# A change to a kernel

A Trainium2 kernel in Tile. Each change is traced through the code before it is run; then its result is given, and at the end why.

## The reference

~~~python
import jax, jax.numpy as jnp
from jax import lax
import numpy as np
D_MODEL = 1024
BATCH = 1
SEQ = 2048
DEPTH = 1
GLA_HEADS = 4
GLA_WIDTH = 512
GLA_DV = GLA_WIDTH // GLA_HEADS
GLA_DK = GLA_DV // 2
GLA_KEY = GLA_HEADS * GLA_DK
GATE_RANK = 16
GATE_NORMALIZER = 16.0
GLA_CHUNK = 64
SG_GROUPS = 4
SG_WIDTH = 512
SG_CH = SG_WIDTH // SG_GROUPS
SG_CHUNK = 128
MIX_WIDTH = GLA_WIDTH + SG_WIDTH
D_FF = -(-8 * D_MODEL // (3 * 256)) * 256
NORM_EPS = 1e-5
W_Q = GLA_KEY
W_K = GLA_KEY
W_V = GLA_WIDTH
W_GLR = GATE_RANK
W_GOUT = GLA_WIDTH
W_SU = SG_WIDTH
W_SV = SG_WIDTH
IN_COLS = W_Q + W_K + W_V + W_GLR + W_GOUT + W_SU + W_SV
SPLITS = (W_Q,
          W_Q + W_K,
          W_Q + W_K + W_V,
          W_Q + W_K + W_V + W_GLR,
          W_Q + W_K + W_V + W_GLR + W_GOUT,
          W_Q + W_K + W_V + W_GLR + W_GOUT + W_SU)
kernel_name = "gla_sgu_parallel_hybrid_block"
def rms_norm(x, w):
    xf = x.astype(jnp.float32)
    y = xf * lax.rsqrt(jnp.mean(xf * xf, axis=-1, keepdims=True) + NORM_EPS)
    return (y * w.astype(jnp.float32)).astype(x.dtype)
def layer_norm(x, w, b):
    xf = x.astype(jnp.float32)
    mu = jnp.mean(xf, axis=-1, keepdims=True)
    var = jnp.mean(jnp.square(xf - mu), axis=-1, keepdims=True)
    y = (xf - mu) * lax.rsqrt(var + NORM_EPS)
    return (y * w.astype(jnp.float32) + b.astype(jnp.float32)).astype(x.dtype)
def gla_chunked(q, k, v, log_a):
    B, T, H, DK = q.shape
    DV = v.shape[-1]
    C = GLA_CHUNK
    N = T // C
    def blk(t):
        return t.reshape(B, N, C, H, t.shape[-1])
    q, k, v, log_a = blk(q), blk(k), blk(v), blk(log_a)
    b = jnp.cumsum(log_a, axis=2)
    b_last = b[:, :, -1:]
    q_dec = q * jnp.exp(b)
    k_inv = k * jnp.exp(-b)
    k_end = k * jnp.exp(b_last - b)
    scores = jnp.einsum('bnihd,bnjhd->bnhij', q_dec, k_inv)
    causal = jnp.tril(jnp.ones((C, C), dtype=bool))
    scores = jnp.where(causal, scores, jnp.zeros((), scores.dtype))
    o_intra = jnp.einsum('bnhij,bnjhe->bnihe', scores, v)
    u = jnp.einsum('bnjhd,bnjhe->nbhde', k_end, v)
    decay = jnp.moveaxis(jnp.exp(b_last[:, :, 0]), 1, 0)
    def step(state, inp):
        d, un = inp
        return d[..., None] * state + un, state
    s0 = jnp.zeros((B, H, DK, DV), q.dtype)
    _, s_prev = lax.scan(step, s0, (decay, u))
    o_inter = jnp.einsum('bnihd,nbhde->bnihe', q_dec, s_prev)
    return (o_intra + o_inter).reshape(B, T, H, DV)
def spatial_gate(u, v, ln_w, ln_b, w_s, b_s):
    B, T, G, Cc = v.shape
    N = T // SG_CHUNK
    v = layer_norm(v, ln_w, ln_b).reshape(B, N, SG_CHUNK, G, Cc)
    causal = jnp.tril(jnp.ones((SG_CHUNK, SG_CHUNK), dtype=bool))
    w = jnp.where(causal, w_s, jnp.zeros((), w_s.dtype))
    mixed = jnp.einsum('gts,bnsgc->bntgc', w, v) + jnp.transpose(b_s)[None, None, :, :, None]
    return u * mixed.reshape(B, T, G, Cc)
def setup_inputs(seed: int = 0) -> dict:
    key = jax.random.key(seed)
    ks = jax.random.split(key, 20)
    f32 = jnp.float32
    def nrm(k, shape, scale):
        return jax.random.normal(k, shape, f32) * scale
    return {
        "x": jax.random.normal(ks[0], (BATCH, SEQ, D_MODEL), f32),
        "norm1_w": 1.0 + nrm(ks[1], (DEPTH, D_MODEL), 0.02),
        "w_in": nrm(ks[2], (DEPTH, D_MODEL, IN_COLS), D_MODEL ** -0.5),
        "w_gate_up": nrm(ks[3], (DEPTH, GATE_RANK, GLA_KEY), GATE_RANK ** -0.5),
        "b_gate_up": nrm(ks[4], (DEPTH, GLA_KEY), 0.1),
        "gla_norm_w": 1.0 + nrm(ks[5], (DEPTH, GLA_DV), 0.02),
        "sg_ln_w": 1.0 + nrm(ks[6], (DEPTH, SG_GROUPS, SG_CH), 0.02),
        "sg_ln_b": nrm(ks[7], (DEPTH, SG_GROUPS, SG_CH), 0.02),
        "sg_w_s": nrm(ks[8], (DEPTH, SG_GROUPS, SG_CHUNK, SG_CHUNK), SG_CHUNK ** -0.5),
        "sg_b_s": 1.0 + nrm(ks[9], (DEPTH, SG_GROUPS, SG_CHUNK), 0.02),
        "w_out": nrm(ks[10], (DEPTH, MIX_WIDTH, D_MODEL), MIX_WIDTH ** -0.5),
        "norm2_w": 1.0 + nrm(ks[11], (DEPTH, D_MODEL), 0.02),
        "w_ffn_gate": nrm(ks[12], (DEPTH, D_MODEL, D_FF), D_MODEL ** -0.5),
        "w_ffn_up": nrm(ks[13], (DEPTH, D_MODEL, D_FF), D_MODEL ** -0.5),
        "w_ffn_down": nrm(ks[14], (DEPTH, D_FF, D_MODEL), D_FF ** -0.5),
        "final_norm_w": 1.0 + nrm(ks[15], (D_MODEL,), 0.02),
    }
def reference(x, norm1_w, w_in, w_gate_up, b_gate_up, gla_norm_w, sg_ln_w, sg_ln_b,
              sg_w_s, sg_b_s, w_out, norm2_w, w_ffn_gate, w_ffn_up, w_ffn_down,
              final_norm_w):
    B, T, _ = x.shape
    f32 = jnp.float32
    h = x
    for l in range(DEPTH):
        n = rms_norm(h, norm1_w[l])
        z = jnp.einsum('btd,dc->btc', n, w_in[l])
        q, k, v, g_lr, g_out, su, sv = jnp.split(z, SPLITS, axis=-1)
        qh = q.reshape(B, T, GLA_HEADS, GLA_DK).astype(f32) * (GLA_DK ** -0.5)
        kh = k.reshape(B, T, GLA_HEADS, GLA_DK).astype(f32)
        vh = v.reshape(B, T, GLA_HEADS, GLA_DV).astype(f32)
        gk = jnp.einsum('btr,rk->btk', g_lr, w_gate_up[l]) + b_gate_up[l]
        log_a = (jax.nn.log_sigmoid(gk.astype(f32)) / GATE_NORMALIZER).reshape(B, T, GLA_HEADS, GLA_DK)
        o = gla_chunked(qh, kh, vh, log_a)
        o = rms_norm(o, gla_norm_w[l]) * jax.nn.silu(g_out.reshape(B, T, GLA_HEADS, GLA_DV).astype(f32))
        o_gla = o.reshape(B, T, GLA_WIDTH).astype(x.dtype)
        su = jax.nn.gelu(su, approximate=False).reshape(B, T, SG_GROUPS, SG_CH)
        sv = jax.nn.gelu(sv, approximate=False).reshape(B, T, SG_GROUPS, SG_CH)
        o_sg = spatial_gate(su, sv, sg_ln_w[l], sg_ln_b[l], sg_w_s[l], sg_b_s[l]).reshape(B, T, SG_WIDTH)
        mix = jnp.concatenate([o_gla, o_sg], axis=-1)
        h = h + jnp.einsum('btc,cd->btd', mix, w_out[l])
        n2 = rms_norm(h, norm2_w[l])
        a = jnp.einsum('btd,df->btf', n2, w_ffn_gate[l])
        bu = jnp.einsum('btd,df->btf', n2, w_ffn_up[l])
        h = h + jnp.einsum('btf,fd->btd', jax.nn.silu(a) * bu, w_ffn_down[l])
    return rms_norm(h, final_norm_w)
_first_inputs = setup_inputs
def setup_inputs(seed=0):
    import zlib
    import numpy as np
    out = dict(_first_inputs(seed))
    spreads = {}
    factors = {'b_gate_up': 3.391,
     'gla_norm_w': 6.367,
     'sg_ln_w': 8.0,
     'sg_ln_b': 8.0,
     'sg_b_s': 7.039,
     'norm2_w': 4.461,
     'final_norm_w': 2.863}
    for name, (base, spread) in spreads.items():
        noise = np.random.default_rng([zlib.crc32(name.encode()), seed]).standard_normal(out[name].shape)
        drawn = base * np.exp(spread * noise) if base else spread * noise
        out[name] = __import__('jax').numpy.asarray(drawn.astype(out[name].dtype))
    for name, factor in factors.items():
        out[name] = (out[name] * factor).astype(out[name].dtype)
    return out
_narrow_inputs = setup_inputs
def setup_inputs(seed=0):
    out = dict(_narrow_inputs(seed))
    wider = {'gla_norm_w': 3.64, 'sg_ln_w': 4.49, 'sg_ln_b': 4.52, 'sg_b_s': 3.78, 'final_norm_w': 3.22}
    for name, times in wider.items():
        mean = out[name].mean()
        out[name] = (mean + times * (out[name] - mean)).astype(out[name].dtype)
    return out
_drawn_inputs = setup_inputs
def setup_inputs(seed=0):
    import zlib
    import numpy as np
    out = dict(_drawn_inputs(seed))
    spreads = {}
    factors = {}
    for name, (base, spread) in spreads.items():
        noise = np.random.default_rng([zlib.crc32(name.encode()), seed]).standard_normal(out[name].shape)
        drawn = base * np.exp(spread * noise) if base else spread * noise
        out[name] = __import__('jax').numpy.asarray(drawn.astype(out[name].dtype))
    for name, factor in factors.items():
        out[name] = (out[name] * factor).astype(out[name].dtype)
    return out
~~~

## The kernel

This version passes the check below. Lines that stand in the diff are not repeated here, as marked.

~~~python
from contextlib import ExitStack
import concourse.bass as bass
import concourse.tile as tile
from concourse import mybir
from concourse.masks import make_identity
from concourse._compat import with_exitstack
F32 = mybir.dt.float32
F32R = mybir.dt.float32r
I32 = mybir.dt.int32
BF16 = mybir.dt.bfloat16
AF = mybir.ActivationFunctionType
ALU = mybir.AluOpType
P = 128
D = 1024
T = 2048
NB = 512
TT = NB // P
KD = D // P
HEADS = 4
DK = 64
DV = 128
RANK = 16
# ... lines 23 to 29 stand in the diff
def hybrid_block(ctx, tc, x, norm1_w, w_in, w_gate_up, b_gate_up, gla_norm_w, sg_ln_w, sg_ln_b,
                 sg_w_s, sg_b_s, w_out, norm2_w, w_ffn_gate, w_ffn_up, w_ffn_down, final_norm_w, out):
    nc = tc.nc
# ... lines 33 to 43 stand in the diff
    def ps():
# ... lines 45 to 110 stand in the diff
    def load_w(srcs, a, b):
        raw = view(rawp, F32, "raw", a, b)
        o = 0
        for s in srcs:
            nc.sync.dma_start(raw[:, :, o:o + s.shape[2]], s)
            o += s.shape[2]
# ... lines 117 to 124 stand in the diff
        nc.tensor.matmul(o, lhsT=lh, rhs=rl, start=False, stop=False)
        nc.tensor.matmul(o, lhsT=lh, rhs=rh, start=False, stop=last)
    def rsq(dst, ss, n, k):
        nc.vector.tensor_scalar(dst, ss, 1.0 / n, EPS, ALU.mult, ALU.add)
        nc.gpsimd.tensor_tensor(dst, dst, half[:, :k], ALU.pow)
    def row_rstd(src):
        junk = tp.tile([P, D], BF16, name="junk", tag="tp")
        st = sm.tile([P, 2], F32, name="st")
        nc.scalar.activation(junk, src, AF.Square, accum_out=st[:, 0:1])
        rsq(st[:, 1:2], st[:, 0:1], D, 1)
# ... lines 135 to 353 stand in the diff
def kernel(**inputs):
    import numpy as _np
    import concourse.bacc as _bacc
    import concourse.tile as _tile
    from concourse import mybir as _mybir
    from concourse.bass_utils import run_bass_kernel_spmd as _run
    nc = _bacc.Bacc("TRN2", target_bir_lowering=False, num_devices=1)
    arrays, args = {}, []
    for name in _INS:
        a = _np.ascontiguousarray(inputs[name])
        arrays[f"in_{name}_dram"] = a
        args.append(nc.dram_tensor(f"in_{name}_dram", a.shape, _mybir.dt.from_np(a.dtype), kind="ExternalInput").ap())
    for i, (shape, dtype) in enumerate(_OUTS):
        dt = _mybir.dt.from_np(_np.dtype(dtype))
        args.append(nc.dram_tensor(f"out_{i}_dram", shape, dt, kind="ExternalOutput").ap())
    with _tile.TileContext(nc) as tc:
        hybrid_block(tc, *args)
    r = _run(nc, [arrays], core_ids=[0])
    got = tuple(r.results[0][f"out_{i}_dram"] for i in range(len(_OUTS)))
    return got[0]
~~~

## The check

Each version is built for the chip and then run in the instruction-level simulator with its race detector on. The run must end, and the outputs must be finite and agree with the reference within bounds. A version can fail by a data race, a semaphore race, a deadlock, NaN or inf, wrong values, a read of memory that it has not written, or a refusal by the build. The simulator fills memory that was never written with NaN and refuses most reads of bytes that still belong to an earlier tile. Tile gives a tile its slot at its first write; tiles of one tag take their slots in the order in which the code first writes them, while other ready work may be reordered; a deadlock over slots is found when the kernel is built.

## Change 1, to the kernel above

~~~diff
--- before.py
+++ after.py
@@ -23,7 +23,7 @@
 CH = 64
 DFF = 2816
 NF = DFF // P
-FH = NF // 2
+FCH = (8, 8, 6)
 EPS = 1e-5
 C_V, C_GLR, C_GOUT, C_SU, C_SV = 512, 1024, 1040, 1552, 2064
 @with_exitstack
@@ -33,11 +33,10 @@
     x2, o2 = x[0], out[0]
     w_in, w_out, w_g, w_u, w_d = w_in[0], w_out[0], w_ffn_gate[0], w_ffn_up[0], w_ffn_down[0]
     const = ctx.enter_context(tc.tile_pool(name="const", bufs=1))
-    big = ctx.enter_context(tc.tile_pool(name="big", bufs=11))
-    xp = ctx.enter_context(tc.tile_pool(name="xp", bufs=4))
-    gp = ctx.enter_context(tc.tile_pool(name="gp", bufs=1))
-    rawp = ctx.enter_context(tc.tile_pool(name="rawp", bufs=3))
+    big = ctx.enter_context(tc.tile_pool(name="big", bufs=14))
+    rawp = ctx.enter_context(tc.tile_pool(name="rawp", bufs=2))
     wp = ctx.enter_context(tc.tile_pool(name="wp", bufs=4))
+    xsp = ctx.enter_context(tc.tile_pool(name="xsp", bufs=2))
     tp = ctx.enter_context(tc.tile_pool(name="tp", bufs=5))
     sm = ctx.enter_context(tc.tile_pool(name="sm", bufs=4))
     psp = ctx.enter_context(tc.tile_pool(name="psp", bufs=8, space=bass.MemoryType.PSUM))
@@ -45,66 +44,33 @@
         return psp.tile([P, 512], F32, name="ps", tag="ps")
     def bigt(dt, name):
         return big.tile([P, 4, 512], dt, name=name, tag="big")
+    def tpt(name, dt=F32):
+        return tp.tile([P, 512], dt, name=name, tag="tp")
     def f32(ap):
         return ap.bitcast(F32)
+    bg = []
+    def tick():
+        for g in list(bg):
+            if next(g, bg) is bg:
+                bg.remove(g)
+    def finish(g):
+        while g in bg:
+            if next(g, bg) is bg:
+                bg.remove(g)
+    def start(g):
+        bg.append(g)
+        return g
+    half = const.tile([P, 4], F32, name="half")
+    nc.vector.memset(half, -0.5)
     ident = const.tile([P, P], F32, name="ident")
     make_identity(nc, ident)
-    NV = 8 + 8 + 2 + 4
-    vecs = const.tile([NV, P], F32, name="vecs")
-    nc.sync.dma_start(vecs[0:8], norm1_w.rearrange("o (t p) -> (o t) p", p=P))
-    nc.sync.dma_start(vecs[8:16], norm2_w.rearrange("o (t p) -> (o t) p", p=P))
-    nc.sync.dma_start(vecs[16:18], b_gate_up.rearrange("o (t p) -> (o t) p", p=P))
-    nc.sync.dma_start(vecs[18:22], sg_ln_w[0])
-    pv = ps()
-    nc.tensor.transpose(pv[:, :NV], vecs, ident[:NV, :NV])
-    cols = const.tile([P, NV], F32, name="cols")
-    nc.vector.tensor_copy(cols, pv[:, :NV])
-    n1c, n2c, bgc, lnwc = cols[:, 0:8], cols[:, 8:16], cols[:, 16:18], cols[:, 18:22]
-    fw = const.tile([P, D], F32, name="fw")
-    nc.sync.dma_start(fw, final_norm_w.partition_broadcast(P))
-    gnw = const.tile([P, DV], F32, name="gnw")
-    nc.sync.dma_start(gnw, gla_norm_w[0].partition_broadcast(P))
-    wup = const.tile([RANK, 2 * P], F32, name="wup")
-    nc.sync.dma_start(wup, w_gate_up[0])
-    half = const.tile([P, 4], F32, name="half")
-    nc.vector.memset(half, -0.5)
-    zeros = const.tile([P, P], F32, name="zeros")
-    nc.vector.memset(zeros, 0.0)
-    carry = const.tile([P, NB // CH, CH], F32, name="carry")
-    nc.vector.memset(carry, 1.0)
-    nc.vector.memset(carry[:, :, 0:1], 0.0)
-    ones = const.tile([P, P], F32, name="ones")
-    nc.vector.memset(ones, 1.0)
-    keep = const.tile([P, P], F32, name="keep")
-    nc.gpsimd.affine_select(keep, ones, [[1, P]], ALU.is_ge, 0.0, base=0, channel_multiplier=-1)
-    nc.vector.memset(keep[0:CH, CH:P], 0.0)
-    keep_i = keep.bitcast(I32)
-    wsT = const.tile([P, 4, P], F32, name="wsT")
-    sgb = const.tile([P, 4, P], F32, name="sgb")
-    lnb_bc = tp.tile([P, 4, P], F32, name="lnb_bc", tag="tp")
-    bs_bc = tp.tile([1, 4, P], F32, name="bs_bc", tag="tp")
-    nc.sync.dma_start(lnb_bc, sg_ln_b[0].partition_broadcast(P))
-    nc.sync.dma_start(bs_bc, sg_b_s[0].unsqueeze(0))
-    for g in range(4):
-        wraw = tp.tile([P, 512], F32, name="wraw", tag="tp")
-        nc.sync.dma_start(wraw[:, :P], sg_w_s[0, g])
-        nc.gpsimd.affine_select(wraw[:, P:2 * P], wraw[:, :P], [[-1, P]], ALU.is_ge, 0.0, base=0, channel_multiplier=1)
-        pw = ps()
-        nc.tensor.transpose(pw[:, :P], wraw[:, P:2 * P], ident)
-        nc.vector.tensor_copy(wsT[:, g, :], pw[:, :P])
-        pb = ps()
-        nc.tensor.matmul(pb[:, :P], lhsT=lnb_bc[:, g, :], rhs=wsT[:, g, :], start=True, stop=False)
-        nc.tensor.matmul(pb[:, :P], lhsT=ones[0:1, :], rhs=bs_bc[:, g, :], start=False, stop=True)
-        nc.vector.tensor_copy(sgb[:, g, :], pb[:, :P])
-    state = const.tile([P, 2, DV], F32, name="state0")
-    nc.vector.memset(state, 0.0)
-    def split(hi, lo, src, scale=None):
-        if scale is None:
-            nc.scalar.copy(hi, src)
-            nc.vector.tensor_tensor(lo, src, f32(hi), ALU.subtract)
-        else:
-            nc.scalar.activation(hi, src, AF.Copy, scale=scale)
-            nc.vector.scalar_tensor_tensor(lo, src, scale, f32(hi), ALU.mult, ALU.subtract)
+    def row_const(w, n, name):
+        t = const.tile([P, n], F32, name=name)
+        nc.sync.dma_start(t, w.partition_broadcast(P))
+        return t
+    def split(hi, lo, src):
+        nc.scalar.copy(hi, src)
+        nc.vector.tensor_tensor(lo, src, f32(hi), ALU.subtract)
     def view(pool, dt, name, a, b):
         t = pool.tile([P, 1024], dt, name=name, tag=name)
         return t[:, :a * b].rearrange("p (a b) -> p a b", b=b)
@@ -117,8 +83,6 @@
         hi, lo = view(wp, F32R, "whi", a, b), view(wp, F32R, "wlo", a, b)
         split(hi, lo, raw)
         return hi, lo
-    def stat_w(w, c0):
-        return load_w([w[:, c0:c0 + P].rearrange("(k p) c -> p k c", p=P)], KD, P)
     def mm3(o, l, r, first, last):
         (lh, ll), (rh, rl) = l, r
         nc.tensor.matmul(o, lhsT=ll, rhs=rh, start=first, stop=False)
@@ -135,219 +99,369 @@
         return st[:, 1:2]
     class Act:
         def __init__(self, nk, name):
+            self.nk = nk
             n = (nk + 3) // 4
             self.hi = [bigt(F32R, f"{name}h{i}") for i in range(n)]
             self.lo = [bigt(F32R, f"{name}l{i}") for i in range(n)]
         def __call__(self, k, a=0, b=NB):
             return self.hi[k // 4][:, k % 4, a:b], self.lo[k // 4][:, k % 4, a:b]
-    def norm_T(xs_src, wcol, name):
-        xs = [bigt(F32, f"{name}xs{i}") for i in range(2)]
-        xv = [xs[t // 2].rearrange("p a b -> p (a b)")[:, (t % 2) * D:(t % 2 + 1) * D] for t in range(TT)]
+        def put(self, i, t, src):
+            s = slice(t * P, (t + 1) * P)
+            split(self.hi[i][:, :, s], self.lo[i][:, :, s], src.rearrange("p (a b) -> p a b", b=P))
+    def row_tiles(u):
+        return [u[t // 2].rearrange("p a b -> p (a b)")[:, (t % 2) * D:(t % 2 + 1) * D] for t in range(TT)]
+    def norm_prep(src, w):
+        xs = xsp.tile([P, D], F32, name="xs")
+        nc.vector.scalar_tensor_tensor(xs, src, row_rstd(src), w, ALU.mult, ALU.mult)
+        return xs
+    def norm_put(res, t, xs):
+        for i in range(2):
+            pt = ps()
+            for k in range(4):
+                nc.tensor.transpose(pt[:, k * P:(k + 1) * P], xs[:, (4 * i + k) * P:(4 * i + k + 1) * P], ident)
+            res.put(i, t, pt)
+    def dma_x(blk):
+        hx = row_tiles([bigt(F32, f"hx{i}") for i in range(2)])
         for t in range(TT):
-            r = row_rstd(xs_src[t])
-            nc.vector.tensor_scalar(xv[t], xs_src[t], r, None, ALU.mult)
-        res = Act(KD, name)
-        for k in range(KD):
-            pt = ps()
+            r = blk * NB + t * P
+            nc.sync.dma_start(hx[t], x2[r:r + P, :])
+        return hx
+    def norm1(hx, nT):
+        xs = norm_prep(hx[0], n1w)
+        for t in range(TT):
+            nxt = norm_prep(hx[t + 1], n1w) if t + 1 < TT else None
+            yield
+            norm_put(nT, t, xs)
+            xs = nxt
+    def tok_group(w, col_list, act, ks=2, order=None, outer=False, done=None, before=None):
+        n = sum(c for _, c in col_list)
+        order = order or list(range(0, act.nk, ks))
+        acc = [None] * TT
+        def load(k0):
+            kk = min(ks, act.nk - k0)
+            return load_w([w[k0 * P:(k0 + kk) * P, c0:c0 + c].rearrange("(k p) c -> p k c", p=P) for c0, c in col_list], kk, n)
+        def products(t, k0, hi, lo):
+            if acc[t] is None:
+                acc[t] = ps()
+            for j in range(hi.shape[1]):
+                mm3(acc[t][:, :n], act(k0 + j, t * P, (t + 1) * P), (hi[:, j, :], lo[:, j, :]),
+                    k0 == order[0] and j == 0, k0 == order[-1] and j == hi.shape[1] - 1)
+        if outer:
+            ws = [load(k0) for k0 in order]
             for t in range(TT):
-                nc.tensor.transpose(pt[:, t * P:(t + 1) * P], xv[t][:, k * P:(k + 1) * P], ident)
-            h, l = res(k)
-            split(h, l, pt, scale=wcol[:, k:k + 1])
-        return res
+                for k0, (hi, lo) in zip(order, ws):
+                    products(t, k0, hi, lo)
+                done(t, acc[t])
+                tick()
+        else:
+            for k0 in order:
+                if before and k0 in before:
+                    finish(before[k0])
+                hi, lo = load(k0)
+                for t in range(TT):
+                    products(t, k0, hi, lo)
+                    if k0 == order[-1]:
+                        done(t, acc[t])
+                tick()
+    def col_load(w, c0):
+        return [load_w([w[k0 * P:(k0 + 4) * P, c0:c0 + 2 * P].rearrange("(k p) c -> p k c", p=P)], 4, 2 * P) for k0 in (0, 4)]
+    def col_pair(ws, act, a=0, b=NB):
+        acc = [ps(), ps()]
+        for i, (hi, lo) in enumerate(ws):
+            for k in range(4):
+                for c in range(2):
+                    cs = slice(c * P, (c + 1) * P)
+                    mm3(acc[c][:, :b - a], (hi[:, k, cs], lo[:, k, cs]), act(4 * i + k, a, b), i + k == 0, i == 1 and k == 3)
+            tick()
+        return acc
+    hx = dma_x(0)
+    n1w = row_const(norm1_w[0], D, "n1w")
+    nT = Act(KD, "nT")
+    for _ in norm1(hx, nT):
+        pass
+    n2w = row_const(norm2_w[0], D, "n2w")
+    fw = row_const(final_norm_w, D, "fw")
+    gnw = row_const(gla_norm_w[0], DV, "gnw")
+    carry = const.tile([P, NB // CH, CH], F32, name="carry")
+    nc.vector.memset(carry, 1.0)
+    nc.vector.memset(carry[:, :, 0:1], 0.0)
+    ones = const.tile([P, P], F32, name="ones")
+    nc.vector.memset(ones, 1.0)
+    keep = const.tile([P, P], F32, name="keep")
+    nc.gpsimd.affine_select(keep, ones, [[1, P]], ALU.is_ge, 0.0, base=0, channel_multiplier=-1)
+    nc.vector.memset(keep[0:CH, CH:P], 0.0)
+    keep_i = keep.bitcast(I32)
+    state = const.tile([P, 2, DV], F32, name="state0")
+    nc.vector.memset(state, 0.0)
+    LR = 96
+    wup = const.tile([LR, 2 * P], F32R, name="wup")
+    glr = const.tile([P, 2, LR], F32, name="glr")
+    nc.gpsimd.memset(glr, 0.0)
+    wsT = const.tile([P, 4, P], F32, name="wsT")
+    sgb = const.tile([P, 4, P], F32, name="sgb")
+    cols = const.tile([P, 6], F32, name="cols")
+    bgc, lnwc = cols[:, 0:2], cols[:, 2:6]
+    def constants():
+        wraw = tpt("wupraw")
+        nc.gpsimd.memset(wraw[:LR, :2 * P], 0.0)
+        for r in range(3):
+            nc.sync.dma_start(wraw[32 * r:32 * r + RANK, :2 * P], w_gate_up[0])
+        nc.scalar.copy(wup, wraw[:LR, :2 * P])
+        nc.vector.tensor_tensor(wup[64:LR], wraw[64:LR, :2 * P], f32(wup[64:LR]), ALU.subtract)
+        vecs = sm.tile([6, P], F32, name="vecs", bufs=1)
+        nc.sync.dma_start(vecs[0:2], b_gate_up.rearrange("o (t p) -> (o t) p", p=P))
+        nc.sync.dma_start(vecs[2:6], sg_ln_w[0])
+        lnb_bc = tp.tile([P, 4, P], F32, name="lnb_bc", tag="tp")
+        bs_bc = tp.tile([1, 4, P], F32, name="bs_bc", tag="tp")
+        nc.sync.dma_start(lnb_bc, sg_ln_b[0].partition_broadcast(P))
+        nc.sync.dma_start(bs_bc, sg_b_s[0].unsqueeze(0))
+        raws = []
+        for i in range(2):
+            wraw = tpt("wraw").rearrange("p (a b) -> p a b", b=P)
+            for j in range(2):
+                nc.sync.dma_start(wraw[:, 2 * j], sg_w_s[0, 2 * i + j])
+                nc.gpsimd.affine_select(wraw[:, 2 * j + 1], wraw[:, 2 * j], [[-1, P]], ALU.is_ge, 0.0, base=0, channel_multiplier=1)
+                raws.append(wraw[:, 2 * j + 1])
+        yield
+        pv = ps()
+        nc.tensor.transpose(pv[:, :6], vecs, ident[:6, :6])
+        nc.vector.tensor_copy(cols, pv[:, :6])
+        pw = ps()
+        for g in range(4):
+            nc.tensor.transpose(pw[:, g * P:(g + 1) * P], raws[g], ident)
+        nc.vector.tensor_copy(wsT, pw.rearrange("p (a b) -> p a b", b=P))
+        yield
+        pb = ps()
+        for g in range(4):
+            o = pb[:, g * P:(g + 1) * P]
+            nc.tensor.matmul(o, lhsT=lnb_bc[:, g, :], rhs=wsT[:, g, :], start=True, stop=False)
+            nc.tensor.matmul(o, lhsT=ones[0:1, :], rhs=bs_bc[:, g, :], start=False, stop=True)
+        nc.vector.tensor_copy(sgb, pb.rearrange("p (a b) -> p a b", b=P))
+    start(constants())
     for blk in range(T // NB):
-        r0 = blk * NB
-        hx = []
-        for t in range(TT):
-            xt = xp.tile([P, D], F32, name="xt", tag="xt")
-            nc.sync.dma_start(xt, x2[r0 + t * P:r0 + (t + 1) * P, :])
-            hx.append(xt)
-        nT = norm_T(hx, n1c, "nT")
-        def tok_group(cols_list, nk=KD, w=w_in, act=nT, ks=2):
-            n = sum(c for _, c in cols_list)
-            acc = [ps() for _ in range(TT)]
-            for k0 in range(0, nk, ks):
-                kk = min(ks, nk - k0)
-                hi, lo = load_w([w[k0 * P:(k0 + kk) * P, c0:c0 + c].rearrange("(k p) c -> p k c", p=P) for c0, c in cols_list], kk, n)
-                for j in range(kk):
-                    k = k0 + j
-                    for t in range(TT):
-                        mm3(acc[t][:, :n], act(k, t * P, (t + 1) * P), (hi[:, j, :], lo[:, j, :]), k == 0, k == nk - 1)
-            return acc
-        def col_tile(w, c0, act):
-            hi, lo = stat_w(w, c0)
-            acc = ps()
-            for k in range(KD):
-                mm3(acc, (hi[:, k, :], lo[:, k, :]), act(k), k == 0, k == KD - 1)
-            return acc
         sv = bigt(F32, "sv")
-        glrT = tp.tile([P, 512], F32, name="glrT", tag="tp")
-        acc = tok_group([(C_SV, 256), (C_GLR, RANK)])
-        pg = ps()
-        for t in range(TT):
-            glr = sm.tile([P, RANK], F32, name="glr")
-            nc.vector.tensor_copy(glr, acc[t][:, 256:256 + RANK])
-            nc.scalar.activation(sv[:, t, 0:256], acc[t][:, 0:256], AF.Gelu)
-            nc.tensor.transpose(pg[:RANK, t * P:(t + 1) * P], glr, ident)
-        nc.vector.tensor_copy(glrT[:RANK], pg[:RANK])
-        eb = gp.tile([P, 2, NB], F32, name="eb")
-        ei = gp.tile([P, 2, NB], F32, name="ei")
-        ee = gp.tile([P, 2, NB], F32, name="ee")
-        dec = gp.tile([P, 2, NB // CH], F32, name="dec", bufs=2)
+        glrT = tp.tile([LR, NB], F32R, name="glrT", tag="tp")
+        def first_done(t, acc):
+            g = glr[:, t % 2]
+            hi = sm.tile([P, RANK], F32R, name="glrhi")
+            nc.scalar.copy(hi, acc[:, 256:256 + RANK])
+            nc.vector.tensor_copy(g[:, 0:RANK], f32(hi))
+            nc.vector.tensor_copy(g[:, 64:64 + RANK], f32(hi))
+            nc.vector.tensor_tensor(g[:, 32:32 + RANK], acc[:, 256:256 + RANK], f32(hi), ALU.subtract)
+            nc.scalar.activation(sv[:, t, 0:256], acc[:, 0:256], AF.Gelu)
+            start(glr_put(t, g))
+        def glr_put(t, g):
+            yield
+            pg = ps()
+            nc.tensor.transpose(pg[:LR, :P], g, ident)
+            nc.vector.tensor_copy(glrT[:, t * P:(t + 1) * P], pg[:LR, :P])
+        tok_group(w_in, [(C_SV, 256), (C_GLR, RANK)], nT, ks=3, outer=True, done=first_done)
+        eu = bigt(F32, "eu")
+        eu2 = bigt(F32, "eu2")
+        eb, ei, ee = eu[:, 0:2], eu[:, 2:4], eu2[:, 0:2]
+        kend = eu2[:, 2:4].rearrange("p a (c b) -> p (a c) b", b=2 * P).rearrange("p t (a b) -> p t a b", b=P)
+        dec = sm.tile([P, 2, NB // CH], F32, name="dec", bufs=2)
+        def decay():
+            yield
+            pks = [ps(), ps()]
+            for p in range(2):
+                nc.tensor.matmul(pks[p], lhsT=wup[:, p * P:(p + 1) * P], rhs=glrT, start=True, stop=True)
+            for p in range(2):
+                pk = pks[p]
+                b = bgc[:, p:p + 1]
+                ab, la, bc = tpt("ab"), tpt("la"), tpt("bc")
+                nc.scalar.activation(ab, pk, AF.Abs, bias=b)
+                nc.vector.tensor_scalar(la, pk, b, 0.0, ALU.add, ALU.min)
+                nc.scalar.activation(ab, ab, AF.Exp, scale=-1.0)
+                nc.scalar.activation(ab, ab, AF.Ln, bias=1.0)
+                nc.vector.tensor_tensor(la, la, ab, ALU.subtract)
+                nc.vector.tensor_tensor_scan(bc, carry.rearrange("p c t -> p (c t)"), la, 0.0, ALU.mult, ALU.add)
+                bc3 = bc.rearrange("p (c t) -> p c t", t=CH)
+                nc.vector.tensor_tensor(la.rearrange("p (c t) -> p c t", t=CH), bc3[:, :, CH - 1:CH].to_broadcast([P, NB // CH, CH]), bc3, ALU.subtract)
+                nc.scalar.activation(eb[:, p, :], bc, AF.Exp, scale=1.0 / 16.0)
+                nc.scalar.activation(ei[:, p, :], bc, AF.Exp, scale=-1.0 / 16.0)
+                nc.scalar.activation(ee[:, p, :], la, AF.Exp, scale=1.0 / 16.0)
+                nc.vector.tensor_copy(dec[:, p, :], eb[:, p, :].rearrange("p (c t) -> p c t", t=CH)[:, :, CH - 1])
+        g_dec = start(decay())
+        ak = col_pair(col_load(w_in, 256), nT)
+        finish(g_dec)
         for p in range(2):
-            pk = ps()
-            nc.tensor.matmul(pk, lhsT=wup[:, p * P:(p + 1) * P], rhs=glrT[:RANK], start=True, stop=True)
-            b = bgc[:, p:p + 1]
-            ab = tp.tile([P, 512], F32, name="ab", tag="tp")
-            la = tp.tile([P, 512], F32, name="la", tag="tp")
-            bc = tp.tile([P, 512], F32, name="bc", tag="tp")
-            nc.scalar.activation(ab, pk, AF.Abs, bias=b)
-            nc.vector.tensor_scalar(la, pk, b, 0.0, ALU.add, ALU.min)
-            nc.scalar.activation(ab, ab, AF.Exp, scale=-1.0)
-            nc.scalar.activation(ab, ab, AF.Ln, bias=1.0)
-            nc.vector.tensor_tensor(la, la, ab, ALU.subtract)
-            nc.vector.tensor_tensor_scan(bc, carry.rearrange("p c t -> p (c t)"), la, 0.0, ALU.mult, ALU.add)
-            bc3 = bc.rearrange("p (c t) -> p c t", t=CH)
-            nc.vector.tensor_tensor(la.rearrange("p (c t) -> p c t", t=CH), bc3[:, :, CH - 1:CH].to_broadcast([P, NB // CH, CH]), bc3, ALU.subtract)
-            nc.scalar.activation(eb[:, p, :], bc, AF.Exp, scale=1.0 / 16.0)
-            nc.scalar.activation(ei[:, p, :], bc, AF.Exp, scale=-1.0 / 16.0)
-            nc.scalar.activation(ee[:, p, :], la, AF.Exp, scale=1.0 / 16.0)
-            nc.vector.tensor_copy(dec[:, p, :], eb[:, p, :].rearrange("p (c t) -> p c t", t=CH)[:, :, CH - 1])
+            nc.vector.tensor_tensor(ei[:, p, :], ak[p], ei[:, p, :], ALU.mult)
+            nc.vector.tensor_tensor(ee[:, p, :], ak[p], ee[:, p, :], ALU.mult)
+        aq = col_pair(col_load(w_in, 0), nT)
         for p in range(2):
-            acc = col_tile(w_in, 256 + p * P, nT)
-            nc.vector.tensor_tensor(ei[:, p, :], acc, ei[:, p, :], ALU.mult)
-            nc.vector.tensor_tensor(ee[:, p, :], acc, ee[:, p, :], ALU.mult)
-        for p in range(2):
-            acc = col_tile(w_in, p * P, nT)
-            nc.vector.scalar_tensor_tensor(eb[:, p, :], acc, DK ** -0.5, eb[:, p, :], ALU.mult, ALU.mult)
+            nc.vector.scalar_tensor_tensor(eb[:, p, :], aq[p], DK ** -0.5, eb[:, p, :], ALU.mult, ALU.mult)
         qd, kinv = eb, ei
-        kend = gp.tile([P, TT, 2, P], F32, name="kend")
-        for t in range(TT):
-            pt = ps()
-            for p in range(2):
-                nc.tensor.transpose(pt[:, p * P:(p + 1) * P], ee[:, p, t * P:(t + 1) * P], ident)
-            nc.vector.tensor_copy(kend[:, t], pt[:, :2 * P].rearrange("p (a b) -> p a b", b=P))
         v = bigt(F32, "v")
-        acc = tok_group([(C_V, 512)])
-        for t in range(TT):
-            nc.scalar.copy(v[:, t, :], acc[t])
+        def kend_put():
+            for t in range(TT):
+                pt = ps()
+                for p in range(2):
+                    nc.tensor.transpose(pt[:, p * P:(p + 1) * P], ee[:, p, t * P:(t + 1) * P], ident)
+                nc.vector.tensor_copy(kend[:, t], pt[:, :2 * P].rearrange("p (a b) -> p a b", b=P))
+                yield
+        g_kend = start(kend_put())
+        tok_group(w_in, [(C_V, 512)], nT, done=lambda t, acc: nc.scalar.copy(v[:, t, :], acc))
+        finish(g_kend)
         states = []
-        scs = []
-        for t in range(TT):
-            pu = [ps(), ps()]
-            for c in range(2):
-                rows = slice(c * CH, (c + 1) * CH)
+        scu = bigt(F32, "scu")
+        scs = [scu[:, t].rearrange("p (h a b) -> p h a b", a=2, b=P) for t in range(TT)]
+        nc.gpsimd.memset(scu, 0.0)
+        def chunks(state):
+            for t in range(TT):
+                pu = [ps(), ps()]
+                for c in range(2):
+                    rows = slice(c * CH, (c + 1) * CH)
+                    for h in range(HEADS):
+                        p, hh = h // 2, h % 2
+                        nc.tensor.matmul(pu[c][hh * DK:(hh + 1) * DK, p * DV:(p + 1) * DV],
+                                         lhsT=kend[rows, t, p, hh * DK:(hh + 1) * DK],
+                                         rhs=v[rows, t, h * DV:(h + 1) * DV], start=True, stop=True)
+                for c in range(2):
+                    states.append(state)
+                    new = sm.tile([P, 2, DV], F32, name="state", tag="state", bufs=2 * TT + 1)
+                    for p in range(2):
+                        nc.vector.scalar_tensor_tensor(new[:, p, :], state[:, p, :], dec[:, p, 2 * t + c:2 * t + c + 1],
+                                                       pu[c][:, p * DV:(p + 1) * DV], ALU.mult, ALU.add)
+                    state = new
+                for hh in range(2):
+                    pq = ps()
+                    for p in range(2):
+                        nc.tensor.matmul(pq[:, p * P:(p + 1) * P],
+                                         lhsT=kinv[hh * DK:(hh + 1) * DK, p, t * P:(t + 1) * P],
+                                         rhs=qd[hh * DK:(hh + 1) * DK, p, t * P:(t + 1) * P], start=True, stop=True)
+                    nc.vector.copy_predicated(scs[t][:, hh], keep_i.unsqueeze(1).to_broadcast([P, 2, P]),
+                                              pq[:, :2 * P].rearrange("p (a b) -> p a b", b=P))
+                yield
+            states.append(state)
+        g_chunks = start(chunks(state))
+        tok_group(w_in, [(C_SV + 256, 256)], nT, ks=4,
+                  done=lambda t, acc: nc.scalar.activation(sv[:, t, 256:512], acc[:, :256], AF.Gelu))
+        def sv_norm():
+            for t in range(TT):
+                st = sm.tile([P, 4, 6], F32, name="bst")
+                mv = sm.tile([P, 4, 2], F32, name="mv")
+                rs = sm.tile([P, 4], F32, name="rs")
+                for g in range(4):
+                    nc.vector.bn_stats(st[:, g, :], sv[:, t, g * P:(g + 1) * P])
+                    nc.vector.bn_aggr(mv[:, g, :], st[:, g, :])
+                rsq(rs, mv[:, :, 1], 1, 4)
+                for g in range(4):
+                    sl = sv[:, t, g * P:(g + 1) * P]
+                    nc.vector.tensor_scalar(sl, sl, mv[:, g, 0:1], rs[:, g:g + 1], ALU.subtract, ALU.mult)
+                yield
+        g_svn = start(sv_norm())
+        gw = bigt(F32, "gw")
+        def gate_done(t, acc):
+            nc.scalar.activation(gw[:, t, :], acc, AF.Silu)
+            g3 = gw[:, t, :].rearrange("p (h e) -> p h e", e=DV)
+            nc.gpsimd.tensor_tensor(g3, g3, gnw.unsqueeze(1).to_broadcast([P, HEADS, DV]), ALU.mult)
+        tok_group(w_in, [(C_GOUT, 512)], nT, done=gate_done)
+        finish(g_chunks)
+        finish(g_svn)
+        state = states.pop()
+        mixT = Act(KD, "mixT")
+        def attend():
+            oms = []
+            for t in range(TT + 2):
+                if t >= 2:
+                    pt = ps()
+                    for h in range(HEADS):
+                        nc.tensor.transpose(pt[:, h * P:(h + 1) * P], oms[t - 2][:, h * DV:(h + 1) * DV], ident)
+                    mixT.put(0, t - 2, pt)
+                if t >= TT:
+                    yield
+                    continue
+                ss = sm.tile([P, HEADS], F32, name="ss")
+                om, sq = tpt("om"), tpt("sq")
+                oms.append(om)
+                pos = [ps(), ps()]
+                for hh in range(2):
+                    for p in range(2):
+                        h = 2 * p + hh
+                        o = pos[hh][:, p * DV:(p + 1) * DV]
+                        nc.tensor.matmul(o, lhsT=scs[t][:, hh, p, :], rhs=v[:, t, h * DV:(h + 1) * DV], start=True, stop=False)
+                        for c in range(2):
+                            nc.tensor.matmul(o[c * CH:(c + 1) * CH],
+                                             lhsT=qd[hh * DK:(hh + 1) * DK, p, t * P + c * CH:t * P + (c + 1) * CH],
+                                             rhs=states[2 * t + c][hh * DK:(hh + 1) * DK, p, :], start=False, stop=True)
                 for h in range(HEADS):
                     p, hh = h // 2, h % 2
-                    nc.tensor.matmul(pu[c][hh * DK:(hh + 1) * DK, p * DV:(p + 1) * DV],
-                                     lhsT=kend[rows, t, p, hh * DK:(hh + 1) * DK],
-                                     rhs=v[rows, t, h * DV:(h + 1) * DV], start=True, stop=True)
+                    nc.scalar.activation(sq[:, :DV], pos[hh][:, p * DV:(p + 1) * DV], AF.Square, accum_out=ss[:, h:h + 1])
+                rsq(ss, ss, DV, HEADS)
+                for h in range(HEADS):
+                    p, hh = h // 2, h % 2
+                    nc.vector.scalar_tensor_tensor(om[:, h * DV:(h + 1) * DV], pos[hh][:, p * DV:(p + 1) * DV], ss[:, h:h + 1],
+                                                   gw[:, t, h * DV:(h + 1) * DV], ALU.mult, ALU.mult)
+                yield
+        g_att = start(attend())
+        def gate_pair(i, acc):
+            sus = []
             for c in range(2):
-                states.append(state)
-                new = sm.tile([P, 2, DV], F32, name="state", tag="state", bufs=2 * TT + 1)
-                for p in range(2):
-                    nc.vector.scalar_tensor_tensor(new[:, p, :], state[:, p, :], dec[:, p, 2 * t + c:2 * t + c + 1],
-                                                   pu[c][:, p * DV:(p + 1) * DV], ALU.mult, ALU.add)
-                state = new
-            sc = tp.tile([P, 2, 2, P], F32, name="sc", tag="sc", bufs=4)
-            nc.gpsimd.memset(sc, 0.0)
-            for hh in range(2):
-                pq = ps()
-                for p in range(2):
-                    nc.tensor.matmul(pq[:, p * P:(p + 1) * P],
-                                     lhsT=kinv[hh * DK:(hh + 1) * DK, p, t * P:(t + 1) * P],
-                                     rhs=qd[hh * DK:(hh + 1) * DK, p, t * P:(t + 1) * P], start=True, stop=True)
-                nc.vector.copy_predicated(sc[:, hh], keep_i.unsqueeze(1).to_broadcast([P, 2, P]),
-                                          pq[:, :2 * P].rearrange("p (a b) -> p a b", b=P))
-            scs.append(sc)
-        gw = bigt(F32, "gw")
-        acc = tok_group([(C_GOUT, 512)])
-        for t in range(TT):
-            nc.scalar.activation(gw[:, t, :], acc[t], AF.Silu)
-            g3 = gw[:, t, :].rearrange("p (h e) -> p h e", e=DV)
-            nc.gpsimd.tensor_tensor(g3, g3, gnw.unsqueeze(1).to_broadcast([P, HEADS, DV]), ALU.mult)
-        mixT = Act(KD, "mixT")
-        for t in range(TT):
-            sc = scs[t]
-            ss = sm.tile([P, HEADS], F32, name="ss")
-            om = tp.tile([P, 512], F32, name="om", tag="tp")
-            sq = tp.tile([P, DV], F32, name="sq", tag="tp")
-            pos = [ps(), ps()]
-            for hh in range(2):
-                for p in range(2):
-                    h = 2 * p + hh
-                    o = pos[hh][:, p * DV:(p + 1) * DV]
-                    nc.tensor.matmul(o, lhsT=sc[:, hh, p, :], rhs=v[:, t, h * DV:(h + 1) * DV], start=True, stop=False)
+                su = tpt("su")
+                nc.scalar.activation(su, acc[c], AF.Gelu)
+                sus.append(su)
+            for c in range(2):
+                g = 2 * i + c
+                pm = ps()
+                for t in range(TT):
+                    nc.tensor.matmul(pm[:, t * P:(t + 1) * P], lhsT=sv[:, t, g * P:(g + 1) * P], rhs=wsT[:, g, :], start=True, stop=True)
+                mx = tpt("mx")
+                nc.vector.scalar_tensor_tensor(mx.rearrange("p (t i) -> p t i", i=P), pm.rearrange("p (t i) -> p t i", i=P),
+                                               lnwc[:, g:g + 1], sgb[:, g, :].unsqueeze(1).to_broadcast([P, TT, P]), ALU.mult, ALU.add)
+                nc.vector.tensor_tensor(mx, mx, sus[c], ALU.mult)
+                h, l = mixT(4 + g)
+                split(h, l, mx)
+        for i in range(2):
+            gate_pair(i, col_pair(col_load(w_in, C_SU + i * 2 * P), nT))
+        n2T = Act(KD, "n2T")
+        def residual(dh, acc, t):
+            sl = hx[t][:, dh * 512:(dh + 1) * 512]
+            nc.vector.tensor_tensor(sl, acc, sl, ALU.add)
+        def norm2_put(t, xs):
+            yield
+            norm_put(n2T, t, xs)
+        def out_done(t, acc):
+            residual(1, acc, t)
+            start(norm2_put(t, norm_prep(hx[t], n2w)))
+        tok_group(w_out, [(0, 512)], mixT, order=[4, 6, 0, 2], before={0: g_att}, done=lambda t, acc: residual(0, acc, t))
+        tok_group(w_out, [(512, 512)], mixT, outer=True, done=out_done)
+        f0 = 0
+        for nf in FCH:
+            last = f0 + nf == NF
+            act = Act(nf, "act")
+            if last and blk + 1 < T // NB:
+                hx_next = dma_x(blk + 1)
+            for f in range(0, nf, 2):
+                c0 = (f0 + f) * P
+                parts = ((0, 256), (256, 512)) if f0 + f == 0 else ((0, 512),)
+                wg, wu = col_load(w_g, c0), col_load(w_u, c0)
+                for a, b in parts:
+                    pg = col_pair(wg, n2T, a, b)
+                    sg = [tpt("sg"), tpt("sg")]
                     for c in range(2):
-                        nc.tensor.matmul(o[c * CH:(c + 1) * CH],
-                                         lhsT=qd[hh * DK:(hh + 1) * DK, p, t * P + c * CH:t * P + (c + 1) * CH],
-                                         rhs=states[2 * t + c][hh * DK:(hh + 1) * DK, p, :], start=False, stop=True)
-            for h in range(HEADS):
-                p, hh = h // 2, h % 2
-                nc.scalar.activation(sq, pos[hh][:, p * DV:(p + 1) * DV], AF.Square, accum_out=ss[:, h:h + 1])
-            rsq(ss, ss, DV, HEADS)
-            for h in range(HEADS):
-                p, hh = h // 2, h % 2
-                nc.vector.scalar_tensor_tensor(om[:, h * DV:(h + 1) * DV], pos[hh][:, p * DV:(p + 1) * DV], ss[:, h:h + 1],
-                                               gw[:, t, h * DV:(h + 1) * DV], ALU.mult, ALU.mult)
-            pt = ps()
-            for h in range(HEADS):
-                nc.tensor.transpose(pt[:, h * P:(h + 1) * P], om[:, h * DV:(h + 1) * DV], ident)
-            split(mixT.hi[0][:, :, t * P:(t + 1) * P], mixT.lo[0][:, :, t * P:(t + 1) * P],
-                  pt.rearrange("p (a b) -> p a b", b=P))
-        acc = tok_group([(C_SV + 256, 256)], ks=4)
-        for t in range(TT):
-            nc.scalar.activation(sv[:, t, 256:512], acc[t][:, :256], AF.Gelu)
-        for t in range(TT):
-            st = sm.tile([P, 4, 6], F32, name="bst")
-            mv = sm.tile([P, 4, 2], F32, name="mv")
-            rs = sm.tile([P, 4], F32, name="rs")
-            for g in range(4):
-                nc.vector.bn_stats(st[:, g, :], sv[:, t, g * P:(g + 1) * P])
-                nc.vector.bn_aggr(mv[:, g, :], st[:, g, :])
-            rsq(rs, mv[:, :, 1], 1, 4)
-            for g in range(4):
-                sl = sv[:, t, g * P:(g + 1) * P]
-                nc.vector.tensor_scalar(sl, sl, mv[:, g, 0:1], rs[:, g:g + 1], ALU.subtract, ALU.mult)
-        for g in range(4):
-            acc = col_tile(w_in, C_SU + g * P, nT)
-            su = tp.tile([P, 512], F32, name="su", tag="tp")
-            nc.scalar.activation(su, acc, AF.Gelu)
-            pm = ps()
-            for t in range(TT):
-                nc.tensor.matmul(pm[:, t * P:(t + 1) * P], lhsT=sv[:, t, g * P:(g + 1) * P], rhs=wsT[:, g, :], start=True, stop=True)
-            mx = tp.tile([P, 512], F32, name="mx", tag="tp")
-            nc.vector.scalar_tensor_tensor(mx.rearrange("p (t i) -> p t i", i=P), pm.rearrange("p (t i) -> p t i", i=P),
-                                           lnwc[:, g:g + 1], sgb[:, g, :].unsqueeze(1).to_broadcast([P, TT, P]), ALU.mult, ALU.add)
-            nc.vector.tensor_tensor(mx, mx, su, ALU.mult)
-            h, l = mixT(4 + g)
-            split(h, l, mx)
-        for dh in range(2):
-            acc = tok_group([(dh * 512, 512)], w=w_out, act=mixT)
-            for t in range(TT):
-                sl = hx[t][:, dh * 512:(dh + 1) * 512]
-                nc.vector.tensor_tensor(sl, acc[t], sl, ALU.add)
-        n2T = norm_T(hx, n2c, "n2T")
-        for fh in range(2):
-            act = Act(FH, "act")
-            for f in range(FH):
-                c0 = (fh * FH + f) * P
-                pg = col_tile(w_g, c0, n2T)
-                sg = tp.tile([P, 512], F32, name="sg", tag="tp")
-                nc.scalar.activation(sg, pg, AF.Silu)
-                pu = col_tile(w_u, c0, n2T)
-                nc.vector.tensor_tensor(sg, pu, sg, ALU.mult)
-                h, l = act(f)
-                split(h, l, sg)
-            wdh = w_d[fh * FH * P:(fh + 1) * FH * P, :]
-            for dh in range(2):
-                acc = tok_group([(dh * 512, 512)], nk=FH, w=wdh, act=act)
-                for t in range(TT):
-                    sl = hx[t][:, dh * 512:(dh + 1) * 512]
-                    nc.vector.tensor_tensor(sl, acc[t], sl, ALU.add)
-        for t in range(TT):
-            r = row_rstd(hx[t])
-            nc.vector.scalar_tensor_tensor(hx[t], hx[t], r, fw, ALU.mult, ALU.mult)
-            nc.sync.dma_start(o2[r0 + t * P:r0 + (t + 1) * P, :], hx[t])
+                        nc.scalar.activation(sg[c][:, :b - a], pg[c][:, :b - a], AF.Silu)
+                    pu = col_pair(wu, n2T, a, b)
+                    for c in range(2):
+                        nc.vector.tensor_tensor(sg[c][:, :b - a], pu[c][:, :b - a], sg[c][:, :b - a], ALU.mult)
+                        h, l = act(f + c, a, b)
+                        split(h, l, sg[c][:, :b - a])
+            if last and blk + 1 < T // NB:
+                nT_next = Act(KD, "nT")
+                g_n1 = start(norm1(hx_next, nT_next))
+            wdh = w_d[f0 * P:(f0 + nf) * P, :]
+            tok_group(wdh, [(0, 512)], act, done=lambda t, acc: residual(0, acc, t))
+            def down_done(t, acc):
+                residual(1, acc, t)
+                if last:
+                    nc.vector.scalar_tensor_tensor(hx[t], hx[t], row_rstd(hx[t]), fw, ALU.mult, ALU.mult)
+                    r = blk * NB + t * P
+                    nc.sync.dma_start(o2[r:r + P, :], hx[t])
+            tok_group(wdh, [(512, 512)], act, outer=last, done=down_done)
+            f0 += nf
+        if blk + 1 < T // NB:
+            finish(g_n1)
+            hx, nT = hx_next, nT_next
 _INS = ['x', 'norm1_w', 'w_in', 'w_gate_up', 'b_gate_up', 'gla_norm_w', 'sg_ln_w', 'sg_ln_b', 'sg_w_s', 'sg_b_s',
         'w_out', 'norm2_w', 'w_ffn_gate', 'w_ffn_up', 'w_ffn_down', 'final_norm_w']
 _OUTS = [((1, 2048, 1024), 'float32')]
~~~

### Trace

1. Hunks in order.
 - `FH` becomes `FCH=(8,8,6)`.
 - Pools: `big` 11→14, `rawp` 3→2, `xp`/`gp` removed, `xsp` (2 bufs) added.
 - Helpers `tick/finish/start` run generators in between groups. Part of the constants moves into a generator. The gate-up product becomes F32R with K=96.
 - `split` loses its scale, and norm weights are applied per row through `n1w`/`n2w`.
 - `stat_w` goes. `col_load/col_pair` take two column tiles in two PSUM banks.
 - The block body is re-ordered. `eb/ei/ee/kend` become views of `eu/eu2`, and scores live in `scu`.
 - FFN chunks are 8, 8, 6, and the next block's norm overlaps the last down projection.

2. SBUF bytes per partition.
 - const: half 32, ident 512, n1w+n2w+fw 12288, gnw 512, carry 2048, ones 512, keep 512, state0 1024, wup 1024, glr 768, wsT 2048, sgb 2048, cols 32. Sum 23360.
 - big 14·8192=114688, rawp 8192, wp 2·4·4096=32768, xsp 8192, tp 5·2048=10240.
 - sm: st 128, vecs 512, glrhi 256, dec 128, state 9216, bst 384, mv 128, rs 128, ss 128. Sum 11008.
 - Total 208448. The Trainium skill's SBUF page gives about 208 KiB usable. It fits by about 4,400 bytes.

3. Weight views hold 1024 elements. ks=3 with 272 columns is 816, ks=4 with 256 is 1024, ks=2 with 512 is 1024. `outer=True` holds 3 loads (order 0,3,6, sizes 3,3,2), 4 for w_out, and 3 for nf=6. `col_load` of wg and wu holds 2+2. All are within 4 slots.

4. Are the constants written before use? The first `tok_group` ticks four times. Tick 1 runs the wup and raw loads, tick 2 writes `cols` and `wsT`, tick 3 writes `sgb`. `decay` reads `wup` and `bgc` later, and `gate_pair` reads `wsT`/`sgb` later still. tp at tick 1 is wupraw, lnb_bc, bs_bc and two wraw, five slots. `glrT` takes wupraw's slot after the wup subtraction. That closes.

5. Is `glrT` complete when `decay` multiplies? `glr_put(3)` reaches its yield at tick 4. In the `ak` col_pair, tick 1 runs `glr_put(3)` to the end, then `decay` to its yield. Tick 2 runs the matmuls. All four column blocks precede them in code.

6. Gate arithmetic. `g` columns 0:16 and 64:80 hold hi, 32:48 lo, and the rest stay zero from the memset. `wup` rows 0:16 and 32:48 hold the rounded weight, and 64:80 the remainder. The sum is hi·wh+lo·wh+hi·wl. The subtraction `wup[64:LR], wraw[64:LR]` starts both inputs at partition 64, one quadrant. Rows 16:32, 48:64 and 80:96 of wraw are memset to zero, so no NaN enters K=96.

7. Views. `kend` from `eu2[:,2:4]` is [P,4,256], strides 512 and 256 merging evenly, then [P,4,2,128]. `ee` is the other half, so no overlap. `kend_put` runs after `ee` was multiplied, and `finish(g_kend)` stands before `chunks`. `scs[t]` is a [P,2,2,128] view, and `memset(scu)` precedes each predicated copy.

8. PSUM. During the ks=4 group `chunks` holds 4 acc + 2 pu + 2 pq = 8, exactly the pool, and each is released by vector work that needs no further bank. `pu` updates need `state` slots: 8 new plus the incoming one is 9, the `bufs`. `states` ends with 9 entries and `pop` leaves 0..7, matching `2*t+c`. `col_pair` interleaves groups in separate banks. `pb` groups share a bank but each closes before the next `start=True`, which clears only bits, not data.

9. Big slots, the suspicion: do 14 suffice? Before mixT: hx 2, nT 4, sv, eu, eu2, v, scu, gw = 12. `finish(g_chunks)` makes eu2 free, 11. The su pair 0 ticks twice, running attend t=0,1. `gate_pair(0)` then first writes mixT hi[1], lo[1]: 13. Tick 3 runs attend t=2, whose `mixT.put(0, 0, pt)` takes hi[0]: 14 if nT hi[0] and lo[0], last read in the first half of su pair 1, are still held. Then lo[0] finds no slot.

10. Can one be released without lo[0]? eu, v, scu and gw are last read by attend t=3. That iteration needs om/sq in tp, and pos banks. The om0 transposes write only `pt`, so om0 is released. PSUM holds the two waiting `pt`, su's 2 acc and 2 pos, 6 of 8. tp holds om2, om3 and sq, 3 of 5. None reads mixT.lo[0]. No later big tile is needed either. Since other ready work may be placed ahead of the waiting write, eu, v, scu or gw (or nT after su pair 1) is released and lo[0] gets a slot. It is a delay, not a cycle.

11. tp in `gate_pair(0)`: om0, om1, two su, mx = 5. The second mx needs the first su or mx, released by the multiply and the split into mixT hi[1]/lo[1], slots already available. `gate_pair(1)`: om2, om3, su, su, mx, likewise.

12. w_out. `order=[4,6,0,2]` starts at k=4 and stops at k=3. `before={0: g_att}` completes mixT 0..3, and attend's six steps are spent by then.

13. n2T. `norm2_put(t)` runs at the tick after done(t+1). t=3's put runs at the first FFN tick, inside part (0,256), whose reads are of t=0,1 only. Part (256,512) comes after. xsp holds at most two.

14. FFN slots: hx 2, n2T 4, two acts 8 = 14. On the last chunk hx_next 2, act 4, n2T 4, hx 2 = 12. `nT_next` is first written in the down group, after the last n2T read, so it can wait for those four. 8+8+6=22=NF, all even; act(6) allocates two pairs but reads only k<6. norm1 needs five nexts and gets 3+4 ticks, with `finish(g_n1)` behind them.

15. Weighing. No wrong index, unwritten read or illegal operand was found, and tile dependencies follow code order through the generators. The riskiest new access is the first write of mixT.lo[0] at attend t=2, a fifteenth live big tile if nT hi[0] and lo[0] are still held. It closes because the last reads of `scs[t]`, `v` and `gw` at t=3 do not depend on it. A pass is expected, with the residual risk in slot scheduling.

Verdict before the run: it passes the check (chance of passing: 77 in 100).

### Result

The version passed the check.

## Why change 1 passed

A near version gave wrong values:

~~~text
output 0 (1, 2048, 1024): relative error 2.178e-02 (under 2e-2 is asked for); farthest at (0, 98, 78): -3.7079825401306152 for -2.290287494659424
~~~

From that version to this one:

~~~diff
--- before.py
+++ after.py
@@ -197,4 +197,5 @@
     wup = const.tile([LR, 2 * P], F32R, name="wup")
     glr = const.tile([P, 2, LR], F32, name="glr")
+    nc.gpsimd.memset(glr, 0.0)
     wsT = const.tile([P, 4, P], F32, name="wsT")
     sgb = const.tile([P, 4, P], F32, name="sgb")
@@ -202,5 +203,4 @@
     bgc, lnwc = cols[:, 0:2], cols[:, 2:6]
     def constants():
-        nc.gpsimd.memset(glr, 0.0)
         wraw = tpt("wupraw")
         nc.gpsimd.memset(wraw[:LR, :2 * P], 0.0)
~~~

The pass depends most on when `glr` is zeroed. `first_done(0)` writes columns 0:16, 32:48 and 64:80 of `glr[:, 0]`, and `glr_put(0)` transposes that half only after its `yield`. Here `nc.gpsimd.memset(glr, 0.0)` is traced directly, before any `first_done`, so its zeros remain only in the unused columns.

In the near version the same memset stands in the generator `constants()`. `start(constants())` runs none of its body, and `norm1` is drained without a tick. The first `tick()` comes after `done(0, acc[0])`. The memset is therefore traced after the three writes and before the transpose of tick 2. Dependencies follow traced order, so the wipe is ordered and no race is reported.

The first 128 columns of `glrT` become zero. For tokens 0 to 127 of the first block the gate is then the bias alone, with wrong decays that also enter the state. The message fits: a finite 2.178e-02 against 2e-2, farthest at token 98. Later tiles write `glr` after the memset. The deciding rule comes from the code: a generator's body is traced at its tick, not at `start`.

On a chip. No chip run of this version is shown, and a pass in the simulator leaves that open.

The trace in hindsight. The forecast was right, but the deciding order was never tested. Step 4 counted the ticks correctly and covered `wup`, `cols`, `wsT` and `sgb`, leaving out `glr`. Step 6 relied on "the rest stay zero from the memset" without placing that memset before `first_done(0)`. Step 15 named `mixT.lo[0]` as the riskiest access.

Step 8 is false in "each is released by vector work": the four `acc` banks are released by `nc.scalar.activation(..., AF.Gelu)`; the count of 8 stands. The SBUF total recounts to 208448 bytes, about 4,400 under about 212,800.

The pass settles the doubt about the big slots as far as the build and simulator go.

To carry over. When setup moves into a generator advanced by ticks, place each of its writes against the first tick, and check that a memset of a shared buffer is traced before the first partial write it must not erase.
